# A change to a kernel

A Trainium2 kernel in raw Bass. Each change is traced through the code before it is run; then its result is given, and at the end why.

## The inputs

From the reference program:

~~~python
D_MODEL = 1024
BATCH = 1
SEQ = 512
DEPTH = 1
CHUNK = 64
N_META = 16
SB_HEADS = 4
SB_HEAD_DIM = 64
SB_WIDTH = SB_HEADS * SB_HEAD_DIM
SSM_WIDTH = D_MODEL // 2
SSM_GROUP = 16
SSM_GROUPS = SSM_WIDTH // SSM_GROUP
SSM_STATE = 64
FFN_DIM = ((8 * D_MODEL // 3 + 127) // 128) * 128
CONV_WIDTH = 3
Q_BLOCK = 128
N_BRANCH = 2
IN_WIDTH = 3 * SB_WIDTH + SSM_WIDTH + N_BRANCH * D_MODEL
RMS_EPS = 1e-6
DT_MIN = 1e-3
DT_MAX = 1e-1
A_RE_MAX = -1e-4
kernel_name = "hybrid_stickbreak_s5_convffn"
_drawn_inputs = setup_inputs
def setup_inputs(seed: int = 0) -> dict:
    key = jax.random.key(seed)
    ks = jax.random.split(key, 24)
    f32 = jnp.float32
    nrm = lambda k, shape, s: (jax.random.normal(k, shape, f32) * s).astype(f32)
    n_idx = jnp.arange(SSM_STATE, dtype=f32)
    log_step = jax.random.uniform(ks[8], (DEPTH, SSM_GROUPS), f32,
                                  math.log(DT_MIN), math.log(DT_MAX))
    return {
        "x": nrm(ks[0], (BATCH, SEQ, D_MODEL), 1.0),
        "meta_tokens": nrm(ks[1], (N_META, D_MODEL), 1.0),
        "norm1_g": 1.0 + nrm(ks[2], (DEPTH, D_MODEL), 0.01),
        "w_in": nrm(ks[3], (DEPTH, D_MODEL, IN_WIDTH), D_MODEL ** -0.5),
        "q_norm_g": 1.0 + nrm(ks[4], (DEPTH, SB_HEAD_DIM), 0.01),
        "k_norm_g": 1.0 + nrm(ks[5], (DEPTH, SB_HEAD_DIM), 0.01),
        "ssm_a_re": -0.5 * (1.0 + nrm(ks[6], (DEPTH, SSM_GROUPS, SSM_STATE), 0.01)),
        "ssm_a_im": math.pi * n_idx + nrm(ks[7], (DEPTH, SSM_GROUPS, SSM_STATE), 0.01),
        "ssm_log_step": log_step,
        "ssm_b_re": nrm(ks[9], (DEPTH, SSM_GROUPS, SSM_STATE, SSM_GROUP), (2 * SSM_GROUP) ** -0.5),
        "ssm_b_im": nrm(ks[10], (DEPTH, SSM_GROUPS, SSM_STATE, SSM_GROUP), (2 * SSM_GROUP) ** -0.5),
        "ssm_c_re": nrm(ks[11], (DEPTH, SSM_GROUPS, SSM_GROUP, SSM_STATE), (2 * SSM_STATE) ** -0.5),
        "ssm_c_im": nrm(ks[12], (DEPTH, SSM_GROUPS, SSM_GROUP, SSM_STATE), (2 * SSM_STATE) ** -0.5),
        "ssm_d": nrm(ks[13], (DEPTH, SSM_GROUPS, SSM_GROUP), 1.0),
        "w_glu": nrm(ks[14], (DEPTH, SSM_WIDTH, SSM_WIDTH), SSM_WIDTH ** -0.5),
        "b_glu": nrm(ks[15], (DEPTH, SSM_WIDTH), 0.01),
        "w_attn_proj": nrm(ks[16], (DEPTH, SB_WIDTH, D_MODEL), SB_WIDTH ** -0.5),
        "w_ssm_proj": nrm(ks[17], (DEPTH, SSM_WIDTH, D_MODEL), SSM_WIDTH ** -0.5),
        "w_o": nrm(ks[18], (DEPTH, D_MODEL, D_MODEL), D_MODEL ** -0.5),
        "norm2_g": 1.0 + nrm(ks[19], (DEPTH, D_MODEL), 0.01),
        "w_up": nrm(ks[20], (DEPTH, D_MODEL, 2 * FFN_DIM), D_MODEL ** -0.5),
        "conv_w": nrm(ks[21], (DEPTH, CONV_WIDTH, 2 * FFN_DIM), CONV_WIDTH ** -0.5),
        "conv_b": nrm(ks[22], (DEPTH, 2 * FFN_DIM), 0.01),
        "w_down": nrm(ks[23], (DEPTH, FFN_DIM, D_MODEL), FFN_DIM ** -0.5),
    }
def setup_inputs(seed=0):
    import zlib
    import numpy as np
    out = dict(_drawn_inputs(seed))
    spreads = {}
    factors = {'norm1_g': 8.0,
     'q_norm_g': 8.0,
     'k_norm_g': 8.0,
     'ssm_a_re': 64.0,
     'ssm_a_im': 40.408,
     'ssm_log_step': 40.328,
     'ssm_b_re': 57.776,
     'ssm_b_im': 57.92,
     'ssm_c_re': 57.32,
     'ssm_c_im': 57.576,
     'b_glu': 58.151,
     'norm2_g': 31.598,
     'conv_b': 32.596}
    for name, (base, spread) in spreads.items():
        noise = np.random.default_rng([zlib.crc32(name.encode()), seed]).standard_normal(out[name].shape)
        drawn = base * np.exp(spread * noise) if base else spread * noise
        out[name] = __import__('jax').numpy.asarray(drawn.astype(out[name].dtype))
    for name, factor in factors.items():
        out[name] = (out[name] * factor).astype(out[name].dtype)
    return out
~~~

## The kernel

This version passes the check below. Parts that the changes do not touch are left out, as marked.

~~~python
from contextlib import ExitStack
import concourse.bass as bass
from concourse import mybir
F32 = mybir.dt.float32
F32R = mybir.dt.float32r
BF16 = mybir.dt.bfloat16
ALU = mybir.AluOpType
ACT = mybir.ActivationFunctionType
P = 128
D = 1024
SEQ = 512
META = 16
L = META + SEQ
LATE0 = 12
UNREAD = 2
LL = L - LATE0
HL, HLL = L // 2, LL // 2
KD = D // P
HEADS, DH = 4, 64
SBW = HEADS * DH
SW = 512
GROUPS, GH, ST = 32, 16, 64
# ... lines 23 to 27 left out
NXT = SEQ // P
COL_A = META + 2 * P
XPARTS = ((0, COL_A), (COL_A, L))
T8 = 8
NC = L // T8
RP = PAIRS // 4
ROUNDS = 4
UT = 11
# ... lines 36 to 46 left out
Q_LAST = 512
(S_STEP, S_MAG, S_SIN, S_SINH, S_COS, S_TH, S_LST, S_LRE, S_N, S_FR, S_FI, S_D2, S_D4, S_DEN, S_NR,
 S_T1, S_T2, S_PHI) = range(18)
U_SSM, U_K, U_Q, U_V, U_GATE, U_GLU, U_LAST, U_PROJ, U_WO, U_UP, U_DOWN, U_END = \
# ... lines 51 to 54 left out
KEY0 = (0, 128, 256, 384, 400)
REGIONS = ((0, 0, 0, 12, 256), (0, 244, 1, 128, 256),
# ... lines 57 to 65 left out
SUM_AT = (0, 272)
SUM_COLS = 272 + 144
Q_SPLIT = 256
VALUE_SPANS = ((0, LATE0, Q_SPLIT), (1, Q_SPLIT, L))
VALUE_BANK = (0, 0, 0, 4)
# ... lines 71 to 77 stand in the diff
         16: [("readout", 3)],
         17: [("scores", 0)], 18: [("suffix", 0)], 19: [("values", 0), ("scores", 1)],
         20: [("suffix", 1)], 21: [("values", 1), ("scores", 2), ("gelu", 0)],
         22: [("suffix", 2)], 23: [("values", 2), ("scores", 3), ("gelu", 1)],
         24: [("suffix", 3)], 25: [("values", 3)]}
MOVES = {2: [("u_write", 0)], 3: [("u_write", 1)], 4: [("u_write", 2), ("u_read", 0)],
         5: [("u_write", 3), ("u_read", 1)],
         7: [("rms_write", 0)], 8: [("rms_read", 0)], 9: [("toep", 0)],
         11: [("norm_write", 0)],
         12: [("norm_read", 0), ("u_read", 2), ("toep", 1), ("y_write", 0)],
         14: [("u_read", 3), ("toep", 2), ("y_write", 1)],
         15: [("toep", 3)], 16: [("y_write", 2)], 18: [("y_write", 3)], 19: [("y_read", 0)]}
# ... lines 90 to 96 stand in the diff
def norm_of(i):
    return (True, i, U_K + i) if i < 2 else (False, i - 2, U_Q + i - 2)
def gate_of(unit):
    return GATE_ORDER[unit - U_GATE if unit < U_GLU else unit - U_GATE - 2]
def is_gate(unit):
# ... lines 102 to 104 left out
R_COLS = (slice(0, 3), slice(3, NXT + 1))
def bank_cols(b):
    return slice(BANK_OFF[b], BANK_OFF[b] + BANK_COLS[b])
def shared_queries(region, other):
    return max(region[3], other[3]), min(region[4], other[4])
def hybrid_trunk(nc, x, meta_tokens, norm1_g, w_in, q_norm_g, k_norm_g, ssm_a_re, ssm_a_im,
                 ssm_log_step, ssm_b_re, ssm_b_im, ssm_c_re, ssm_c_im, ssm_d, w_glu, b_glu,
                 w_attn_proj, w_ssm_proj, w_o, norm2_g, w_up, conv_w, conv_b, w_down, out):
    u_dram = nc.dram_tensor("u_dram", (SW, T8, NC), F32, kind="Internal").ap()
# ... lines 114 to 117 left out
    with ctx:
# ... lines 119 to 124 left out
        ps = ctx.enter_context(nc.psum_tensor("ps", [P, 8, 512], F32))
# ... lines 126 to 131 left out
        ident = sb("ident", [P, P])
# ... lines 133 to 140 left out
        cdup = alloc(start, "cdup", [P, 2, 4, 2, ST])
# ... lines 142 to 149 left out
        vT = [gates[:, v_at + i * L:v_at + (i + 1) * L] for i in range(2)]
# ... lines 151 to 158 left out
        v2 = alloc(mix, "v2", [P, 5, HEADS, 2 * DH], F32R)
# ... lines 160 to 164 left out
        ident_bf = alloc(mix, "ident_bf", [P, P], BF16)
        mask = alloc(mix, "mask", [P, P], BF16)
        mask_last = alloc(mix, "mask_last", [P, META], BF16)
# ... lines 168 to 173 left out
        uc = alloc(early, "uc", [P, 2, 2 * RP, NC])
# ... lines 175 to 185 left out
        toep = alloc(early, "toep", [P, 2 * RP, P])
# ... lines 187 to 213 left out
        ql2 = [alloc(heads, f"ql2{i}", [P, LL], F32R) for i in range(2)]
# ... lines 215 to 222 left out
        qh2 = [alloc(scr, f"qh2{i}", [P, LL], F32R) for i in range(2)]
# ... lines 224 to 242 left out
        drained = sem("drained")
# ... lines 244 to 277 left out
        pw_set = sem("pw_set")
# ... lines 279 to 283 left out
        h_dve = sem("h_dve")
# ... lines 285 to 288 left out
        kern_set = sem("kern_set")
# ... lines 290 to 299 left out
        v_t = sem("v_t")
        vh_set = sem("vh_set")
        vl_set = sem("vl_set")
# ... lines 303 to 365 left out
        act_link = sem("act_link")
        dve_link = sem("dve_link")
        pool_link = sem("pool_link")
        def psum2(bank, width, part=slice(0, P)):
            return ps[part, bank:bank + 2, 0:width]
# ... lines 371 to 380 stand in the diff
            if unit < U_V:
                return qT[:, unit - U_Q, 0:LL], HLL
            if unit < U_GATE:
                return vT[unit - U_V], HL
            return gate[gate_of(unit)], HLL
        def map_part(eng, link, r, c, t, n=RP):
            shape = [P, n, T8 + 1, GH]
            t = t[:, 0:n * (T8 + 1) * GH].rearrange("p (r n h) -> p r n h", r=n, h=GH)
            for r0 in range(0, RP, n):
                pr = slice(r * RP + r0, r * RP + r0 + n)
# ... lines 391 to 396 left out
                link(eng.tensor_tensor(o, o, t, ALU.subtract if c else ALU.add))
# ... lines 398 to 410 left out
        def cmul(eng, link, o, a, b, t):
            link(eng.tensor_tensor(o[0], a[0], b[0], ALU.mult))
            link(eng.tensor_tensor(t, a[1], b[1], ALU.mult))
            link(eng.tensor_tensor(o[0], o[0], t, ALU.subtract))
# ... lines 415 to 417 left out
        def move_taps(eng, r):
# ... lines 419 to 422 left out
            for j in range(T8):
                p0 = GH * (T8 - 1 - j)
                eng.dma_start(toep[p0:p0 + GH, :, GH * j:P],
# ... lines 426 to 428 left out
        def _(sp):
            def in_cols(c0):
                return w_in[0].rearrange("(k p) c -> p k c", p=P)[:, :, c0:c0 + P]
            def load(slot, parts):
                at = 0
                for src in parts:
                    n = src.shape[1] * src.shape[2]
                    sp.dma_start(raw[slot][:, at:at + n].rearrange("p (k c) -> p k c", c=src.shape[2]),
                                 src).then_inc(raw_in[slot], 16)
                    at += n
            def halved(src):
                k = src.shape[1]
                return [src[:, 0:(k + 1) // 2, :], src[:, (k + 1) // 2:k, :]]
            def source(unit):
# ... lines 443 to 452 left out
                if unit < U_PROJ:
                    c0 = 2 * P * (unit - U_GLU)
                    return halved(w_glu[0].rearrange("(k p) c -> p k c", p=P)[:, :, c0:c0 + 2 * P])
                if unit < U_WO:
                    c0 = P * (unit - U_PROJ)
                    return [w[0].rearrange("(k p) c -> p k c", p=P)[:, :, c0:c0 + P]
                            for w in (w_attn_proj, w_ssm_proj)]
                c0 = P * (unit - U_WO)
                return halved(w_o[0].rearrange("(k p) c -> p k c", p=P)[:, :, c0:c0 + P])
            def up_source(f, part):
                src = w_up[0].rearrange("(k p) c -> p k c", p=P)
                return halved(src[:, :, bass.ds(f * P + part * FFN, P)])
            def down_source(m, half):
                src = w_down[0].rearrange("(k p) c -> p k c", p=P)[:, half * UT:(half + 1) * UT, :]
# ... lines 467 to 469 left out
            sp.dma_start(xtok[0:META, NXT, :], meta_tokens).then_inc(x_in[NXT], 16)
# ... lines 471 to 489 left out
            for dst, src in rows:
                sp.dma_start(dst, src).then_inc(par_in, 16)
            def u_write(r):
                sp.wait_ge(drained, r + 1)
                sp.dma_start(u_dram[r * P:(r + 1) * P], uy[:, r % 2]).then_inc(u_out[r], 16)
            def u_read(r):
# ... lines 496 to 498 left out
                src = u_dram[r * P:(r + 1) * P].rearrange("(g h) j c -> j h g c", h=GH)
                for j in range(T8):
                    p0 = GH * (T8 - 1 - j)
                    sp.dma_start(uc[p0:p0 + GH, r % 2], src[j]).then_inc(u_in[r], 16)
# ... lines 503 to 531 left out
            def norm_read(_):
                sp.wait_ge(norm_out, 64)
                for i in range(4):
                    w = HL if norm_of(i)[0] else HLL
                    for h in range(2):
                        sp.dma_start(halves(sq[i][h * DH:h * DH + DH, 0:2 * w], w),
                                     norm_dram[2 * i + h, :, 0:w]
                                     .partition_broadcast(DH)).then_inc(norm_in[i], 16)
# ... lines 540 to 557 left out
            def down_load(m):
                for half in range(2):
                    sp.wait_ge(lo_ready, m * 2 + (U_DOWN - 1 + half))
# ... lines 561 to 576 left out
        def _(pool):
# ... lines 578 to 620 left out
            def small():
# ... lines 622 to 628 left out
                link(pool.tensor_scalar(s(S_NR), pw[:, 0, 1, :], 1.0, None, ALU.subtract))
# ... lines 630 to 634 left out
                tt(S_FI, S_T1, S_T2, ALU.subtract)
# ... lines 636 to 640 left out
            def powers():
# ... lines 642 to 645 left out
                pool.nop().then_inc(pw_set, 1)
            def b_factor():
# ... lines 648 to 650 left out
                for g in range(2):
                    part = slice(ST * g, ST * g + ST)
                    link(pool.tensor_copy(bpair[part, :, :, 2 * GH * g:2 * GH * g + GH], bb[part]))
            def input_map(r):
# ... lines 655 to 658 left out
                for r0 in range(0, RP, n):
                    pr = slice(r * RP + r0, r * RP + r0 + n)
# ... lines 661 to 666 left out
            def output_map(r, parts):
                if r >= HOUTS:
                    pool.wait_ge(y_ps, r - HOUTS + 1)
                for c in parts:
                    map_part(pool, link, r, c, pt, RP if r < 2 else RP // 2)
                pool.nop().then_inc(h_pool, 1)
# ... lines 673 to 675 left out
            link(pool.memset(toep[:], 0.0))
# ... lines 677 to 681 left out
            b_factor()
            input_map(0)
            pool.wait_ge(ct_set, 1)
            pool.wait_ge(xt_ps, 2 * KD)
# ... lines 686 to 692 stand in the diff
            output_map(3, (1,))
            input_map(3)
            tri = pt[:, 0:P]
            link(pool.memset(tri, -1.0))
# ... lines 697 to 700 left out
            link(pool.tensor_copy(ident_bf[:], ident[:]))
            link(pool.memset(mask[:], NEG))
            link(pool.affine_select(out=mask[:], in_=mask[:], compare_op=ALU.is_ge, fill=0.0,
                                    base=0, pattern=[[-1, P]], channel_multiplier=1))
            first = Q_LAST - KEY0[4]
            link(pool.memset(mask_last[:], 0.0))
            link(pool.affine_select(out=mask_last[:], in_=mask_last[:], compare_op=ALU.is_ge,
                                    fill=NEG, base=-first, pattern=[[0, META]],
                                    channel_multiplier=1))
            pool.affine_select(out=mask_last[:], in_=mask_last[:], compare_op=ALU.is_gt,
                               fill=NEG, base=first, pattern=[[1, META]],
# ... lines 712 to 736 left out
        def _(act):
            link = linker(act, act_link)
            def split(unit, slot, n):
# ... lines 740 to 742 left out
                act.activation(hi[slot][:, 0:n * P], raw[slot][:, 0:n * P], ACT.Copy)\
# ... lines 744 to 761 left out
            def token_root(part):
# ... lines 763 to 765 left out
                act.activation(rt[:, 2, c], rt[:, 2, c], ACT.Exp, scale=-0.5).then_inc(rt_a, 1)
# ... lines 767 to 772 left out
            def turned_x(part):
                c0, c1 = XPARTS[part]
# ... lines 775 to 793 left out
            act.activation(sm[:, S_SINH, :], sm[:, S_TH, :], ACT.Sin, scale=0.5)\
# ... lines 795 to 799 left out
            for k in range(KD):
                act.activation(xh[:, k], hT[:, k], ACT.Copy, scale=g1[:, k:k + 1])\
                    .then_inc(xh_set, 1)
            def squares(i):
                is_k, t, unit = norm_of(i)
                w = L if is_k else LL
                act.wait_ge(drained, unit + 1)
# ... lines 807 to 810 left out
            def norms(_):
# ... lines 812 to 816 left out
                act.activation(row_r, row_r, ACT.Exp, scale=-0.5).then_inc(rs_a, 1)
            def turns(i):
                if i == 0:
                    act.wait_ge(ang_set, 1)
                    link(act.activation(rot[:, 0], rot[:, 1], ACT.Sin, scale=0.5))
                    act.activation(rot[:, 1], rot[:, 1], ACT.Sin)
                    act.preload_act_table_set("natural_log_exp_and_others")
                    act.activation(rot[:, 0], rot[:, 0], ACT.Square, scale=2.0 ** 0.5)\
                       .then_inc(sin_set, 1)
            def prep(r):
                act.wait_ge(g_t, r + 1)
                for c in range(2):
                    ins = act.activation(win[:, c], ps[:, 4 + c, :], ACT.Copy)
# ... lines 830 to 833 left out
                for g in range(2):
                    for i in range(2):
                        p0 = ST * i + 2 * GH * g
                        ins = act.activation(kern[:].rearrange("h (r i g) c -> h g i r c", i=2, g=2)
                                             [:, g, i],
                                             ps[p0:p0 + GH, 6, 0:RP // 2 * P]
                                             .rearrange("h (r c) -> h r c", c=P), ACT.Copy)
# ... lines 841 to 847 stand in the diff
                act.preload_act_table_set("gelu_apprx_tanh_and_others")
                act.wait_ge(y_ps, r + 1)
                if r:
                    act.wait_ge(y_out[r - 1], 16 * T8)
                act.activation(yg[:].rearrange("p (i g) c -> p g i c", g=2),
                               psum2(6, HL).rearrange("p g (i c) -> p g i c", c=NC),
                               ACT.Gelu_apprx_tanh).then_inc(yg_set, 1)
# ... lines 855 to 860 left out
            def head(h):
# ... lines 862 to 864 left out
                act.activation(k2[h % 2][own, :], kT[own, h // 2], ACT.Copy).then_inc(kh_set, 1)
                for part in (own, other):
                    ins = act.activation(qh2[h % 2][part, :], qT[own, h // 2, 0:LL], ACT.Copy)
                ins.then_inc(qh_set, 1)
            def scores(h):
# ... lines 870 to 872 left out
                for two in (BANKS[0:2], BANKS[2:4]):
# ... lines 874 to 881 left out
                    for b in two:
                        o = bank_cols(b)
                        ins = act.activation(aw[:, o], aw[:, o], ACT.Exp, scale=-1.0)
# ... lines 885 to 890 left out
                for n, b in enumerate(BANKS):
                    act.wait_ge(soft_set, AB * h + n + 1)
                    act.activation(awh[:, bank_cols(b)], aw[:, bank_cols(b)], ACT.Copy)\
                        .then_inc(soft_hi, 1)
            def suffix(h):
# ... lines 896 to 902 left out
                for b in range(AB):
                    act.wait_ge(prob_set, AB * h + b + 1)
                    act.activation(awh[:, bank_cols(b)], aw[:, bank_cols(b)], ACT.Copy)\
# ... lines 906 to 934 left out
            def evacuate(unit):
                if unit < U_HEADS:
                    act.wait_ge(unit_done, unit + 1)
                if unit < U_K:
# ... lines 939 to 944 left out
                    ins.then_inc(drained, 1)
                elif unit < U_HEADS:
# ... lines 947 to 949 left out
                    act.activation(halves(dst, w), psum2(2 * (unit % 2), w), ACT.Copy)\
                        .then_inc(gate_raw if is_gate(unit) else drained, 1)
# ... lines 952 to 960 left out
            def glu_hi(unit):
                act.wait_ge(av_ps, HEADS)
                for mm in range(2):
                    m = 2 * (unit - U_GLU) + mm
                    act.wait_ge(glu_val, m + 1)
                    act.activation(sh[:, m], gt[mm][:], ACT.Copy).then_inc(sh_set, 1)
# ... lines 967 to 989 left out
            def mixed_hi(m):
                act.wait_ge(m_sum, m + 1)
                act.activation(mh[:, m], ma[m % 2][:], ACT.Copy).then_inc(mh_set, 1)
# ... lines 993 to 1002 left out
            for m in range(KD):
# ... lines 1004 to 1007 left out
                act.activation(xh[:, m, 0:LL], hT[:, m, LATE0:L], ACT.Copy,
                               scale=cols[:, COL_N2 + m:COL_N2 + m + 1]).then_inc(zh_set, 1)
# ... lines 1010 to 1017 left out
            act.activation(rb[:, 0:LL], rb[:, 0:LL], ACT.Exp, scale=-0.5).then_inc(r2_a, 1)
            act.preload_act_table_set("silu_and_others")
            def cast_product(f, s):
                act.wait_ge(act_p, f + 1)
                act.activation(ah[:, bass.ds(f, 1), :].rearrange("p a c -> p (a c)"), cv[s][:, 1],
                               ACT.Copy).then_inc(ah_set, 1)
            def up(f, s, tiles=KD):
                for part in range(2):
# ... lines 1026 to 1031 left out
                    act.activation(cv[s][:, part], ut[s][:, part, 2:2 + SEQ], ACT.Identity,
                                   bias=cols[:, bass.ds(m + COL_CB, 1)],
                                   scale=cols[:, bass.ds(m + COL_CW, 1)]).then_inc(cv_a, 1)
# ... lines 1035 to 1047 left out
            def turned(m, s, stored):
# ... lines 1049 to 1051 left out
                act.activation(yt[s][:], ps[:, 4 + s, :].rearrange("p (t c) -> p t c", c=P),
                               ACT.Copy).then_inc(yt_set, 1)
# ... lines 1054 to 1066 left out
            for c in range(2):
                act.wait_ge(yt_ps, KD + c)
                act.activation(yt[1][:, 2 * c:2 * c + 2],
                               ps[:, 5 + c, 0:2 * P].rearrange("p (t c) -> p t c", c=P),
                               ACT.Copy).then_inc(yt_set, 1)
        @block.vector
        def _(dve):
# ... lines 1074 to 1110 left out
            def turned_x(part):
                c0, c1 = XPARTS[part]
                for k in range(1, KD, 2):
                    dve.wait_ge(xt_ps, part * KD + k + 1)
                    dve.tensor_copy(hT[:, k, c0:c1], ps[:, x_bank(part, k), 0:c1 - c0])\
# ... lines 1116 to 1122 left out
            def angles():
# ... lines 1124 to 1128 left out
                link(dve.tensor_scalar(s(S_N), s(S_N), ROUND_MAGIC, None, ALU.subtract))
# ... lines 1130 to 1140 left out
            sr = slice(ROW_STEP, ROW_STEP + PAIRS)
            dve.tensor_copy(stack[sr, 0, :].rearrange("r (g p) -> r g p", g=2),
                            lst[sr].unsqueeze(2).broadcast_to([PAIRS, 2, ST]))\
# ... lines 1144 to 1163 left out
            dve.tensor_tensor(skip_i[:], ident[0:GH, 0:GH].unsqueeze(1)
                              .broadcast_to([GH, GROUPS, GH]),
                              colc[0:GH, ROW_SKIP:ROW_SKIP + GROUPS].unsqueeze(2)
                              .broadcast_to([GH, GROUPS, GH]), ALU.mult)
            for k in range(KD):
                dve.wait_ge(xh_set, k + 1)
                dve.scalar_tensor_tensor(xl[:, k], hT[:, k], g1[:, k:k + 1], xh[:, k].bitcast(F32),
                                         ALU.mult, ALU.subtract).then_inc(x_ready, 1)
# ... lines 1172 to 1177 stand in the diff
            def rounded(o, n):
                link(dve.tensor_scalar(n, o, 1.0 / TWO_PI, ROUND_MAGIC, ALU.mult, ALU.add))
                link(dve.tensor_scalar(n, n, ROUND_MAGIC, None, ALU.subtract))
            def angle(part):
                ang, n = rot[:, 1], rot[:, 0]
# ... lines 1183 to 1203 left out
            def columns(i):
# ... lines 1205 to 1209 left out
                for c in range(2):
                    src = ps[:, 4 + c, :].rearrange("p (r g h) -> p r g h", g=2, h=GH)
                    for g in range(2):
                        part = slice(ST * g, ST * g + ST)
                        ins = dve.tensor_scalar(ct[part, c], src[part, :, g, :], 1.0 - 2.0 * c,
                                                None, ALU.mult)
                ins.then_inc(ct_set, 1)
            def norms(_):
                dve.wait_ge(rs_a, 1)
                newton(row_r, row_v, row_t).then_inc(rows_set, 1)
            def scale(i):
                is_k, tile, _ = norm_of(i)
# ... lines 1222 to 1227 left out
            def prep(r):
# ... lines 1229 to 1232 left out
            def state(r):
                pr = slice(r * RP, (r + 1) * RP)
# ... lines 1235 to 1239 left out
                first, second = mod[:, 0:2], mod[:, 2:4]
# ... lines 1241 to 1246 left out
                dve.tensor_tensor(first, both_in, twice(cos), ALU.mult)
# ... lines 1248 to 1250 left out
                link(dve.tensor_tensor(m[1], m[1], m[2], ALU.subtract))
# ... lines 1252 to 1254 left out
                link(dve.tensor_tensor(first, second, twice(cos), ALU.mult))
                link(dve.tensor_tensor(second, second, twice(sin), ALU.mult))
                if r:
                    dve.wait_ge(y_ps, r)
                def forward(c, op):
                    return dve.tensor_tensor(xst[:, c, :, 1:NC], m[c][:, :, 0:NC - 1],
                                             m[3 - c][:, :, 0:NC - 1], op)
                forward(0, ALU.subtract)
                forward(1, ALU.add).then_inc(st_set, 1)
# ... lines 1264 to 1270 stand in the diff
            def readout(r):
                if r == ROUNDS - 1:
                    head(0)
                    head(1)
            def head(h):
                own, other = halves_of(h)
                dve.wait_ge(kh_set, h + 1)
                dve.tensor_tensor(k2[h % 2][other, :], kT[own, h // 2],
                                  k2[h % 2][own, :].bitcast(F32), ALU.subtract)\
                   .then_inc(kl_set, 1)
                dve.wait_ge(qh_set, h + 1)
                for part in (own, other):
                    ins = dve.tensor_tensor(ql2[h % 2][part, :], qT[own, h // 2, 0:LL],
                                            qh2[h % 2][own, :].bitcast(F32), ALU.subtract)
                ins.then_inc(ql_set, 1)
            def scores(h):
                def soft_part(n):
                    dve.wait_ge(soft_hi, AB * h + n + 1)
                    o = bank_cols(BANKS[n])
                    dve.tensor_tensor(awl[:, o], aw[:, o], awh[:, o].bitcast(F32), ALU.subtract)\
                       .then_inc(soft_lo, 1)
                def later_sums():
# ... lines 1293 to 1295 left out
                    s2, s3, s4 = (aw[:, BANK_OFF[g[0]] + g[1]:][:, 0:g[4] - g[3]]
                                  for g in REGIONS[4:7])
# ... lines 1298 to 1303 left out
                def later_low():
                    dve.wait_ge(later_hi, h + 1)
                    dve.tensor_tensor(lal[:], later[:], lah[:].bitcast(F32), ALU.subtract)\
                       .then_inc(later_lo, 1)
                for n, b in enumerate(BANKS):
# ... lines 1309 to 1317 left out
            def suffix(h):
                if h:
                    att_split(h - 1)
                for b in range(AB):
                    dve.wait_ge(prob_hi, AB * h + b + 1)
                    o = bank_cols(b)
                    dve.tensor_tensor(awl[:, o], aw[:, o], awh[:, o].bitcast(F32), ALU.subtract)\
# ... lines 1325 to 1327 left out
            def values(h):
                dve.wait_ge(av_low, h + 1)
                part = slice(DH * (h % 2), DH * (h % 2) + DH)
                for bank, q0, q1 in VALUE_SPANS:
                    ins = dve.tensor_tensor(att_sum[part, q0 - LATE0:q1 - LATE0],
# ... lines 1333 to 1433 left out
            def product_lo(f, s_):
                dve.wait_ge(ah_set, f + 1)
                at = bass.ds(f, 1)
                dve.tensor_tensor(al[:, at, :].rearrange("p a c -> p (a c)"), cv[s_][:, 1],
                                  ah[:, at, :].bitcast(F32).rearrange("p a c -> p (a c)"),
                                  ALU.subtract).then_inc(al_set, 1)
# ... lines 1440 to 1492 left out
        def _(pe):
# ... lines 1494 to 1501 left out
            def product(slot, tile0, count, bank, width, pair, col0, ready=None, first=0,
                        stride=1, total=None, seen=0, skip=0):
                total = count if total is None else total
                for k in range(count):
                    if ready is not None:
                        pe.wait_ge(ready, seen + first + k + 1)
# ... lines 1508 to 1524 left out
            pe.transpose(ps[:, 0, P:P + KD], gain[:], ident[0:KD, 0:KD]).then_inc(cols_t, 1)
            idle_products(8)
            def turn_x(part, k):
                mine = ((NXT, 0), (0, META), (1, META + P)) if part == 0 else ((2, 0), (3, P))
# ... lines 1529 to 1535 left out
                for i, c0 in mine:
                    n = P if i < NXT else META
                    ins = pe.transpose(ps[:, x_bank(part, k), c0:c0 + n],
                                       xtok[0:n, i, k * P:(k + 1) * P], ident[0:n, 0:n])
# ... lines 1540 to 1560 left out
            def columns(i):
                if i:
                    pe.wait_ge(par_in, 16 * PAR_DMAS)
                    pe.transpose(ps[:, 6, 0:P], stack[:, 1, :], ident[:])
                    n2 = NCOLS - P
                    pe.transpose(ps[:, 6, P:P + n2], stack[0:n2, 2, :], ident[0:n2, 0:n2])\
# ... lines 1567 to 1569 left out
                for c in range(2):
                    for t in range(4):
                        ins = pe.transpose(ps[:, 4 + c, t * P:(t + 1) * P],
                                           cdup[:, c, t].rearrange("p d s -> p (d s)"), ident[:])
                ins.then_inc(cols_t, 1)
            def norms(_):
                pe.wait_ge(sq_ready, 4)
                for c in range(2):
                    for i in range(4):
                        c0 = c * (HL if norm_of(i)[0] else HLL)
                        ins = pe.matmul(ps[NORM_TILE * i:NORM_TILE * (i + 1), 6 + c, 0:HL],
                                        sel[:, i], sq[i][:, c0:c0 + HL],
                                        start=True, stop=True)
                ins.then_inc(ss_ps, 1)
            def prep(r):
                pe.wait_ge(g_ready, r + 1)
                for c in range(2):
                    for i in range(RP):
                        ins = pe.transpose(ps[:, 4 + c, i * P:(i + 1) * P],
# ... lines 1589 to 1596 stand in the diff
                            i = 2 * k + half
                            p0 = ST * half
                            ins = pe.matmul(ps[p0:p0 + 3 * GH, 6, k * P:(k + 1) * P],
                                            bpair[:, c, r * RP + i, :],
                                            hout[r % HOUTS][:, c, i, 0:T8, :]
# ... lines 1602 to 1604 left out
            def state(r):
                pe.wait_ge(win_set, r + 1)
                pe.wait_ge(u_in[r], 16 * T8)
                for g in range(2 * RP):
                    part = slice(ST * (g % 2), ST * (g % 2) + ST)
                    for c in range(2):
                        w0 = (g // 2) * P + ST * (g % 2)
                        ins = pe.matmul(ps[part, 4 + c, (g // 2) * NC:(g // 2 + 1) * NC],
                                        win[:, c, w0:w0 + ST], uc[:, r % 2, g, :],
                                        start=True, stop=True)
                ins.then_inc(st_ps, 1)
            def readout(r):
# ... lines 1617 to 1624 stand in the diff
                        ins = pe.matmul(group_out(g), hout[r % HOUTS][part, c, g // 2, 1:T8 + 1, :]
                                        .rearrange("p i h -> p (i h)"),
                                        xst[part, c, g // 2, :], start=False, stop=c == 1,
                                        skip_group_check=True)
                ins.then_inc(y_ps, 1)
            def group_out(g):
# ... lines 1631 to 1639 stand in the diff
            used_unit = []
            def scores(h):
                pe.wait_ge(kl_set, h + 1)
                pe.wait_ge(ql_set, h + 1)
                for bank in BANKS:
                    if bank == 0:
# ... lines 1646 to 1668 stand in the diff
                return part[:, a:a + q1 - q0]
            def suffix(h):
                for n, b in enumerate(BANKS):
                    pe.wait_ge(soft_lo, AB * h + n + 1)
                    for part in (awh, awl):
                        pe.matmul(ps[:, 4 + b, 0:BANK_COLS[b]], negtri[:], part[:, bank_cols(b)],
                                  start=False, stop=True, skip_group_check=True)
                for a, b in OWN_SUMS:
                    g, behind = REGIONS[a], REGIONS[b]
                    q0, q1 = shared_queries(g, behind)
                    o = g[1] + q0 - g[3]
                    for part in (awh, awl):
                        pe.matmul(ps[:, 4 + g[0], o:o + q1 - q0], negones[:],
                                  soft_cols(part, behind, q0, q1), start=False, stop=True,
                                  skip_group_check=True)
                pe.wait_ge(later_lo, h + 1)
                for a, i in ALL_SUMS:
                    g = REGIONS[a]
                    at = SUM_AT[i]
                    n_ = min(g[4] - g[3], (272, 144)[i])
                    o = g[1] + g[4] - g[3] - n_
                    for part in (lah, lal):
                        ins = pe.matmul(ps[:, 4 + g[0], o:o + n_], negones[:],
                                        part[:, at:at + n_], start=False, stop=True,
                                        skip_group_check=True)
                ins.then_inc(suf_ps, 1)
            def values(h):
                if h == 0:
                    pe.wait_ge(vl_set, 2)
                pe.wait_ge(prob_lo, AB * h + AB)
                for bank, q0, q1 in VALUE_SPANS:
                    mine = [g for g in REGIONS if q0 <= g[3] and g[4] <= q1]
                    for n, g in enumerate(mine):
                        a = BANK_OFF[g[0]] + g[1]
                        for i, ww in enumerate((awh, awl)):
                            ins = pe.matmul(ps[:, VALUE_BANK[h] + bank, g[3] - q0:g[4] - q0],
                                            v2[:, g[2], h, :],
                                            ww[:, a:a + g[4] - g[3]], start=n == 0 and i == 0,
                                            stop=n == len(mine) - 1 and i == 1,
                                            skip_group_check=True)
                ins.then_inc(av_ps, 1)
            steps = {"columns": columns,
                     "norms": norms, "prep": prep, "state": state, "readout": readout,
                     "scores": scores, "suffix": suffix, "values": values, "turn_v": turn_v}
# ... lines 1713 to 1720 stand in the diff
                        or (name, i) == ("columns", 1):
                    for s_, n in used67:
                        pe.wait_ge(s_, n)
                steps[name](i)
                if name == "columns" and i == 0:
                    used45[:] = [(ct_set, 1)]
                if name == "columns" and i == 1:
                    used67[:] = [(cols_set, 1)]
# ... lines 1729 to 1735 stand in the diff
                if name == "state":
                    used45[:] = [(st_read, i + 1)]
                if name == "readout":
                    used67[:] = [(yg_set, i + 1)]
                if name == "values":
                    used45[:] = [(av_sum, i + 1)] if VALUE_BANK[i] == 4 else []
                    used67[:] = []
                    if VALUE_BANK[i] != 4:
                        used_unit[:] = [(av_sum, i + 1)]
            def left(unit):
                if unit < U_GATE:
                    return drained, unit + 1
# ... lines 1748 to 1752 left out
            for unit in range(U_PLAIN):
                for name, i in STEPS.get(unit, []):
                    if name in steps:
                        run(name, i)
            for unit in range(U_PLAIN, U_PROJ):
# ... lines 1758 to 1765 left out
                bank = 2 * slot
# ... lines 1767 to 1776 left out
                else:
                    ready = x_ready if unit == U_PLAIN else None
                    late = U_Q <= unit < U_V or unit >= U_GATE
                    width, col0 = (HLL, LATE0) if late else (HL, 0)
                    ins = product(slot, 0, KD, bank, width, x_pair, col0, ready=ready,
                                  skip=UNREAD if unit >= U_GATE else 0)
                ins.then_inc(unit_done, 1)
                for name, i in STEPS.get(unit, []):
# ... lines 1785 to 1861 left out
            def down(m, s):
# ... lines 1863 to 1866 left out
                for half in range(2):
                    pe.wait_ge(lo_ready, m * 2 + (U_DOWN + 1 + half))
# ... lines 1869 to 1892 left out
            for half in range(2):
                pe.wait_ge(lo_ready, U_END - 1 + half)
# ... lines 1895 to 1910 left out
def kernel(**inputs):
# ... lines 1912 to 1917 left out
    for name in _INS:
        a = _np.ascontiguousarray(inputs[name])
        arrays[f"in_{name}_dram"] = a
        args.append(nc.dram_tensor(f"in_{name}_dram", a.shape, _mybir.dt.from_np(a.dtype),
                                   kind="ExternalInput").ap())
    args.append(nc.dram_tensor("out_0_dram", (1, SEQ, D), F32, kind="ExternalOutput").ap())
    hybrid_trunk(nc, *args)
    return _run(nc, [arrays], core_ids=[0]).results[0]["out_0_dram"]
~~~

## The check

Each version is built for the chip and then run in the instruction-level simulator with its race detector on. The run must end, and the outputs must be finite and agree with the reference within bounds. A version can fail by a data race, a semaphore race, a deadlock, NaN or inf, wrong values, a read of memory that it has not written, or a refusal by the build. The simulator fills memory that was never written with NaN and refuses most reads of bytes that still belong to an earlier tile. The race detector takes semaphore waits and drains, with what follows from them, as order. Queue order serves between TensorE's matmuls and transposes, except in the row-tile case below; on another engine it does not order a compute instruction's write after an earlier compute instruction's read, whatever the distance. It also counts as data races, when nothing orders them, two engines on one PSUM bank and 32-partition quadrant, reads included; two matmuls from different row tiles of one tiling mode into one bank and quadrant; and two Pool instructions in which different Q7 cores both read or both write the same 16 partitions, the cores being counted from each operand's start partition. A wait on an engine's compute instruction covers its earlier compute instructions. Most reads of SBUF or PSUM bytes last written under another tensor's name are refused, padding included.

## Change 1, to the kernel above

~~~diff
--- before.py
+++ after.py
@@ -71,7 +71,7 @@
 STEPS = {0: [("angle", 0)], 1: [("angle", 1)], 2: [("columns", 0), ("angle", 2)],
          3: [("turns", 0)], 4: [("columns", 1), ("turns", 1)],
          5: [("square", 0)], 6: [("square", 1)],
-         7: [("square", 2)], 8: [("square", 3), ("prep", 0)], 9: [("state", 0), ("norms", 0)],
+         7: [("square", 2), ("out_map", 1)], 8: [("square", 3), ("prep", 0)], 9: [("state", 0), ("norms", 0)],
          10: [("prep", 1), ("out_map", 2)], 11: [("readout", 0), ("state", 1)],
          12: [("prep", 2), ("turn_v", 0), ("out_map", 3)] + [("scale", i) for i in range(4)], 13: [("readout", 1), ("state", 2)],
          14: [("prep", 3), ("turn_v", 1)], 15: [("readout", 2), ("state", 3)],
@@ -90,7 +90,7 @@
 WO_FIRST = (6, 3)
 GLU_BANKS = (2, 0, 6, 4)
 NORM_TILE = 32
-TURN_BANK = (4, 4)
+TURN_AT = ((7, 0, 0, 4), (6, 256, 4, 5))
 HOUTS = 3
 ROW_ARE, ROW_AIM, ROW_STEP, ROW_SKIP = 0, 32, 64, 96
 COL_CW, COL_CB, COL_N2, COL_BG, COL_QG, COL_KG, NCOLS = 0, 132, 176, 184, 188, 189, 190
@@ -371,10 +371,10 @@
         def halves_of(h):
             own = DH * (h % 2)
             return slice(own, own + DH), slice(DH - own, P - own)
-        def turned_v(t):
-            return [(k0, k1, ps[:, TURN_BANK[t] + bank, 0:(k1 - k0) * P]
+        def turned_v():
+            return [(k0, k1, ps[:, bank, c0:c0 + (k1 - k0) * P]
                      .rearrange("p (k h d) -> p k h d", h=2, d=DH))
-                    for bank, k0, k1 in ((0, 0, 4), (1, 4, 5))]
+                    for bank, c0, k0, k1 in TURN_AT]
         def unit_tile(unit):
             if unit < U_Q:
                 return kT[:, unit - U_K], HL
@@ -686,7 +686,7 @@
             output_map(0, (0, 1))
             pool.tensor_copy(decay[:, :, 1:NC], sm[:, S_D2, :].unsqueeze(2)
                              .broadcast_to([P, PAIRS, NC - 1])).then_inc(decay_set, 1)
-            output_map(1, (0, 1))
+            output_map(1, (1,))
             input_map(1)
             output_map(2, (1,))
             input_map(2)
@@ -841,7 +841,7 @@
                 ins.then_inc(kern_raw, 1)
             def turn_v(t):
                 act.wait_ge(v_t, t + 1)
-                for k0, k1, src in turned_v(t):
+                for k0, k1, src in turned_v():
                     ins = act.activation(v2[:, k0:k1, 2 * t:2 * t + 2, 0:DH], src, ACT.Copy)
                 ins.then_inc(vh_set, 1)
             def readout(r):
@@ -1172,6 +1172,8 @@
             def out_map(r):
                 if r >= HOUTS:
                     dve.wait_ge(y_ps, r - HOUTS + 1)
+                if r == 1:
+                    dve.wait_ge(pw_set, 1)
                 map_part(dve, link, r, 0, mod_flat)
                 dve.nop().then_inc(h_dve, 1)
             mod_flat = mod[:].rearrange("p i r c -> p (i r c)")
@@ -1264,7 +1266,7 @@
             def turn_v(t):
                 dve.wait_ge(vh_set, t + 1)
                 h = slice(2 * t, 2 * t + 2)
-                for k0, k1, src in turned_v(t):
+                for k0, k1, src in turned_v():
                     ins = dve.tensor_tensor(v2[:, k0:k1, h, DH:2 * DH], src,
                                             v2[:, k0:k1, h, 0:DH].bitcast(F32), ALU.subtract)
                 ins.then_inc(vl_set, 1)
@@ -1589,8 +1591,8 @@
                                            g_in[:, c, i].rearrange("p j h -> p (j h)"), ident[:])
                 ins.then_inc(g_t, 1)
                 pe.wait_ge(h_pool, r + 1)
-                if r >= 2:
-                    pe.wait_ge(h_dve, r - 1)
+                if r:
+                    pe.wait_ge(h_dve, r)
                 for k in range(RP // 2):
                     for c in range(2):
                         for half in range(2):
@@ -1617,8 +1619,10 @@
                 pe.wait_ge(kern_out[r], 16 * T8)
                 pe.wait_ge(st_set, r + 1)
                 for g in range(2 * RP):
-                    pe.matmul(group_out(g), toep[:, g, :], uc[:, r % 2, g, :], start=g < 2,
-                              stop=False, skip_group_check=True)
+                    for half in range(2):
+                        part = slice(ST * half, ST * half + ST)
+                        pe.matmul(group_out(g)[part], toep[:, g, part], uc[:, r % 2, g, :],
+                                  start=g < 2, stop=False, skip_group_check=True)
                 for c in range(2):
                     for g in range(2 * RP):
                         part = slice(ST * (g % 2), ST * (g % 2) + ST)
@@ -1631,9 +1635,11 @@
                 return ps[:, 6 + g % 2, (g // 2) * NC:(g // 2 + 1) * NC]
             def turn_v(t):
                 pe.wait_ge(drained, U_V + t + 1)
-                for kb in range(5):
-                    ins = pe.transpose(ps[:, TURN_BANK[t] + kb // 4, (kb % 4) * P:(kb % 4 + 1) * P],
-                                       vT[t][:, KEY0[kb]:KEY0[kb] + P], ident[:])
+                for bank, c0, k0, k1 in TURN_AT:
+                    for kb in range(k0, k1):
+                        o = c0 + (kb - k0) * P
+                        ins = pe.transpose(ps[:, bank, o:o + P],
+                                           vT[t][:, KEY0[kb]:KEY0[kb] + P], ident[:])
                 ins.then_inc(v_t, 1)
             used45 = [(xt_a, KD), (xt_d, KD)]
             used67 = [(xt_a, KD), (xt_d, KD)]
@@ -1646,23 +1652,27 @@
                         ins.then_inc(z_part, 1)
                         for s_, n in used45:
                             pe.wait_ge(s_, n)
-                    mine = [g for g in REGIONS if g[0] == bank]
-                    for n, (_, c0, kb, q0, q1) in enumerate(mine):
-                        for i, qq in enumerate((qh2, ql2)):
+                    first = True
+                    for _, c0, kb, q0, q1 in [g for g in REGIONS if g[0] == bank]:
+                        if kb == 4:
+                            pe.matmul(ps[:, 4 + bank, c0:c0 + META], ident_bf[:],
+                                      mask_last[:], start=first, stop=False,
+                                      skip_group_check=True)
+                            first = False
+                        elif q0 < KEY0[kb] + P:
+                            n_ = KEY0[kb] + P - q0
+                            pe.matmul(ps[:, 4 + bank, c0:c0 + n_], ident_bf[:],
+                                      mask[:, P - n_:P], start=first, stop=False,
+                                      skip_group_check=True)
+                            first = False
+                    for _, c0, kb, q0, q1 in [g for g in REGIONS if g[0] == bank]:
+                        for qq in (qh2, ql2):
                             ins = pe.matmul(ps[:, 4 + bank, c0:c0 + q1 - q0],
                                             k2[h % 2][:, KEY0[kb]:KEY0[kb] + P],
                                             qq[h % 2][:, q0 - LATE0:q1 - LATE0],
-                                            start=n == 0 and i == 0, stop=False,
+                                            start=first, stop=qq is ql2,
                                             skip_group_check=True)
-                        if kb == 4:
-                            ins = pe.matmul(ps[:, 4 + bank, c0:c0 + META], ident_bf[:],
-                                            mask_last[:], start=False, stop=True,
-                                            skip_group_check=True)
-                        elif q0 < KEY0[kb] + P:
-                            n_ = KEY0[kb] + P - q0
-                            ins = pe.matmul(ps[:, 4 + bank, c0:c0 + n_], ident_bf[:],
-                                            mask[:, P - n_:P], start=False, stop=True,
-                                            skip_group_check=True)
+                            first = False
                 ins.then_inc(z_ps, 1)
             def soft_cols(part, region, q0, q1):
                 a = BANK_OFF[region[0]] + region[1] + q0 - region[3]
@@ -1713,8 +1723,7 @@
             def run(name, i):
                 if name == "scores" and i == 0:
                     pe.wait_ge(masks_set, 4)
-                bank = {"turn_v": TURN_BANK}.get(name, (0,) * 4)[i]
-                if bank == 4 or name in ("prep", "state", "scores") or (name, i) == ("columns", 0):
+                if name in ("prep", "state", "scores") or (name, i) == ("columns", 0):
                     for s_, n in used45 if name != "scores" else ():
                         pe.wait_ge(s_, n)
                 if name in ("norms", "prep", "readout", "scores") \
@@ -1729,7 +1738,7 @@
                 if name == "norms":
                     used67[:] = [(ss_v, 1)]
                 if name == "turn_v":
-                    used45[:] = [(vl_set, i + 1)]
+                    used67.append((vl_set, i + 1))
                 if name == "prep":
                     used45[:] = [(win_set, i + 1)]
                     used67[:] = [(kern_raw, i + 1)]
~~~

### Trace

**1. Hunks in order.**
- `STEPS[7]` gains `("out_map", 1)`, a DVE job.
- `TURN_AT = ((7, 0, 0, 4), (6, 256, 4, 5))` replaces banks 4 and 5 for the value transposes. Key blocks 0-3 go to bank 7 columns 0:512 and block 4 goes to bank 6 columns 256:384.
- `turned_v()` reads from those places.
- Pool's `output_map(1, (1,))` drops component 0.
- ACT and DVE `turn_v` read through `turned_v()`.
- DVE `out_map` waits `pw_set` for r = 1.
- PE `prep` waits `h_dve >= r` for r >= 1.
- PE `readout` splits the Toeplitz matmul into two 64-column halves.
- PE `turn_v` writes through `TURN_AT`.
- `scores` puts the mask matmuls first, with `start=first`.
- `run` drops the `used45` wait for `turn_v`.
- After `turn_v`, `used67.append((vl_set, i + 1))` replaces the `used45` assignment.

**2. `out_map` counts.** DVE now runs `out_map` for r = 1, 2, 3 at units 7, 10 and 12, so `h_dve` reaches 1, 2, 3. PE `prep(1)` at unit 10 waits 1, `prep(2)` at unit 12 waits 2, and `prep(3)` at unit 14 waits 3. Pool still adds one to `h_pool` for each round. Values and waits match.

**3. Inputs of the moved half-map.** Does DVE read the powers before they are written? Pool increments `pw_set` at the end of `powers()`, and `if r == 1: dve.wait_ge(pw_set, 1)` covers it. A Pool `nop` carries that increment, and the body of `powers()` is partly left out, as is that of `small()`. `ct` is DVE's own product from unit 2. The scratch `mod_flat` is first used at unit 7 instead of 10; its allocation line is left out, so an alias with early tiles cannot be decided. No cycle is visible: Pool reaches `powers()` before `output_map(0)`.

**4. Split readout.** PAIRS is 16 (32 groups, two to a pair), so RP = 4 and g runs 0..7. For g = 0, half 0 writes bank 6 partitions 0:64 with start, and half 1 writes 64:128 with start. The Trainium skill's PSUM page says `first_mm` clears the bank over the written quadrants, so the halves clear disjoint quadrants. g = 1 does the same in bank 7. g = 2..7 write other columns, NC = 66 each, without start. The later `hout` matmuls use rows 0:64 for even g into bank 6 and rows 64:128 for odd g into bank 7, so different row tiles do not share a bank. Legal and numerically the same.

**5. Scores.** In each bank the first matmul alone carries `start=True`, now a mask where the bank has one. For key block 0 with q0 = 12, `n_` = 116 and the operand is `mask[:, 12:128]`, as before. Later matmuls add where bits are set and overwrite elsewhere. The mask is added once per region in both versions. A bank with no mask reaches the first `qh2` matmul with `first` still True. The sum order changes only in rounding. `masks_set` is still awaited before `scores(0)`.

**6. Banks 4 and 5 after the move.** `state(2)` at unit 13 waits `used45` = `(win_set, 3)`, set by `prep(2)`. `prep(3)` waits `(st_read, 3)`. `turn_v` no longer touches these banks, so dropping its entry loses nothing.

**7. Banks 6 and 7 before `turn_v(0)`.** At unit 12 PE runs `run("prep", 2)` and then `run("turn_v", 0)`. `prep` waits `used67` = `(yg_set, 1)`, left by `readout(0)`, so ACT's Gelu read of banks 6 and 7 is finished; bank 7 is free. `prep(2)` then writes the kernels to `ps[p0:p0 + 3 * GH, 6, k * P:(k + 1) * P]` for k = 0, 1: bank 6 columns 0:256. It records `used67[:] = [(kern_raw, 3)]`.
ACT reads these from `ps[p0:p0 + GH, 6, 0:RP // 2 * P]` with p0 = `ST * i + 2 * GH * g` = 0, 32, 64, 96, one strip in each quadrant, ending in `ins.then_inc(kern_raw, 1)`.

**8. Does `turn_v(0)` wait for that read?** The two wait lists in `run` name `("prep", "state", "scores")` and `("norms", "prep", "readout", "scores")`, plus `columns`. `turn_v` is in neither, so `used67` is only appended to after it, never awaited before it. Inside `turn_v` the only wait is `pe.wait_ge(drained, U_V + t + 1)`. PE thus issues four transposes to bank 7, then the one for block 4 to bank 6 columns 256:384, all 128 partitions, with nothing requiring `kern_raw >= 3`.

**9. Could `drained` supply the order?** With four SSM units, two K and two Q, U_V = 8, so the threshold is 9, given by evacuating unit 8. Units alternate between two bank pairs (`psum2(2 * (unit % 2), w)`), so unit 10's product already needs unit 8 evacuated. That is before unit 12's `prep(2)` writes the kernels ACT is to read. The increment therefore precedes the kernel read and cannot cover it. Later units from U_GATE up to U_HEADS increment `gate_raw` instead.

**10. Do disjoint columns save it?** Kernels hold 0:256 and the transpose 256:384, so no bytes overlap. But PSUM exclusion is by bank and quadrant: the Trainium skill's PSUM page reports that a TensorE write beside a ScalarE read raises a collision even at disjoint columns. The check counts that as a data race. TensorE order covers only PE's own matmuls.

**11. Second trip.** At unit 14 `prep(3)` is followed by `turn_v(1)`, threshold 10 on `drained`, again met early. ACT's read that gives `kern_raw` 4 is unordered with the bank 6 transpose. `prep(3)` itself waited for `readout(1)`'s `yg_set` 2. The lines between the kernel matmuls and the end of PE `prep` are left out; their visible partner is the `used67` entry, which would be pointless had `prep` itself waited for `kern_raw`.

**12. Afterwards.** `readout(1)` waits `(kern_raw, 3)` and `(vl_set, 1)`, and `readout(2)` waits `(kern_raw, 4)` and `(vl_set, 2)`. The departing side is closed; only the entering side of `turn_v` is open.

**13. Weighing.** Counts, starts and masks hold. The possible alias of `mod` at unit 7 is undecided. The firm fault is the bank 6 transpose of `turn_v(0)` against ACT's read of `prep(2)`'s kernels: same bank, all four quadrants, no semaphore between. The forecast is a data race of the PSUM bank kind.

Verdict before the run: it fails with a data race (chance of passing: 8 in 100).

### Result

The version failed with a data race.

~~~text
PsumBankConflict: PSUM bank conflict (core 0): Activation READ(ps) and the earlier PE WRITE(ps) both use PSUM bank 6, partitions 0-31, and nothing orders them: the earlier instruction is PE instruction #765 and engine Activation is only synchronized with PE instructions through #760.
Prior Instruction I-3631 :  PE Matmult out=[dt.float32@ps_set+3328:[[4096, 128], [1, 128]]] in=[dt.float32@ident_set:[[128, 128], [1, 128]], dt.float32@gates_set+2032:[[8256, 128], [1, 128]]] start_tensor_calc=True stop_tensor_calc=True is_transpose=True tile_size=(128, 128) tile_position=(0, 0)  update:S[v_t]++1
Current Instruction I-1082 : ACT Activation wait:S[kern_out1]>=128 out=[dt.float32@kern_set:[[1024, 16], [512, 2], [1, 128]]] in=[dt.float32@ps_set+3072:[[4096, 16], [1, 256]], 0, 1, 0] func=ActivationFunctionType.Copy 
~~~

## Why change 1 failed

Another version passed the same check. Against the failing version (the hunks that bear on the fault; 3 others are left out):

~~~diff
--- before.py
+++ after.py
@@ -72,9 +72,9 @@
          3: [("turns", 0)], 4: [("columns", 1), ("turns", 1)],
          5: [("square", 0)], 6: [("square", 1)],
          7: [("square", 2), ("out_map", 1)], 8: [("square", 3), ("prep", 0)], 9: [("state", 0), ("norms", 0)],
-         10: [("prep", 1), ("out_map", 2)], 11: [("readout", 0), ("state", 1)],
-         12: [("prep", 2), ("turn_v", 0), ("out_map", 3)] + [("scale", i) for i in range(4)], 13: [("readout", 1), ("state", 2)],
-         14: [("prep", 3), ("turn_v", 1)], 15: [("readout", 2), ("state", 3)],
+         10: [("prep", 1), ("turn_v", 0), ("out_map", 2)], 11: [("readout", 0), ("state", 1)],
+         12: [("prep", 2), ("turn_v", 1), ("out_map", 3)] + [("scale", i) for i in range(4)], 13: [("readout", 1), ("state", 2)],
+         14: [("prep", 3), ("turn_v", 2)], 15: [("readout", 2), ("state", 3)],
          16: [("readout", 3)],
          17: [("scores", 0)], 18: [("suffix", 0)], 19: [("values", 0), ("scores", 1)],
          20: [("suffix", 1)], 21: [("values", 1), ("scores", 2), ("gelu", 0)],
@@ -90,7 +90,7 @@
 WO_FIRST = (6, 3)
 GLU_BANKS = (2, 0, 6, 4)
 NORM_TILE = 32
-TURN_AT = ((7, 0, 0, 4), (6, 256, 4, 5))
+TURN_BANK = 7
 HOUTS = 3
 ROW_ARE, ROW_AIM, ROW_STEP, ROW_SKIP = 0, 32, 64, 96
 COL_CW, COL_CB, COL_N2, COL_BG, COL_QG, COL_KG, NCOLS = 0, 132, 176, 184, 188, 189, 190
@@ -371,10 +371,13 @@
         def halves_of(h):
             own = DH * (h % 2)
             return slice(own, own + DH), slice(DH - own, P - own)
-        def turned_v():
-            return [(k0, k1, ps[:, bank, c0:c0 + (k1 - k0) * P]
-                     .rearrange("p (k h d) -> p k h d", h=2, d=DH))
-                    for bank, c0, k0, k1 in TURN_AT]
+        def turned_v(i):
+            if i == 0:
+                return (v2[:, 4, :, 0:DH], v2[:, 4, :, DH:2 * DH],
+                        ps[:, TURN_BANK, 0:2 * P].rearrange("p (h d) -> p h d", d=DH))
+            h = slice(2 * (i - 1), 2 * i)
+            return (v2[:, 0:4, h, 0:DH], v2[:, 0:4, h, DH:2 * DH],
+                    ps[:, TURN_BANK, :].rearrange("p (k h d) -> p k h d", h=2, d=DH))
         def unit_tile(unit):
             if unit < U_Q:
                 return kT[:, unit - U_K], HL
@@ -1633,13 +1632,12 @@
                 ins.then_inc(y_ps, 1)
             def group_out(g):
                 return ps[:, 6 + g % 2, (g // 2) * NC:(g // 2 + 1) * NC]
-            def turn_v(t):
-                pe.wait_ge(drained, U_V + t + 1)
-                for bank, c0, k0, k1 in TURN_AT:
-                    for kb in range(k0, k1):
-                        o = c0 + (kb - k0) * P
-                        ins = pe.transpose(ps[:, bank, o:o + P],
-                                           vT[t][:, KEY0[kb]:KEY0[kb] + P], ident[:])
+            def turn_v(i):
+                mine = ((0, 4), (1, 4)) if i == 0 else [(i - 1, kb) for kb in range(4)]
+                pe.wait_ge(drained, U_V + (1 if i == 1 else 2))
+                for n, (t, kb) in enumerate(mine):
+                    ins = pe.transpose(ps[:, TURN_BANK, n * P:(n + 1) * P],
+                                       vT[t][:, KEY0[kb]:KEY0[kb] + P], ident[:])
                 ins.then_inc(v_t, 1)
             used45 = [(xt_a, KD), (xt_d, KD)]
             used67 = [(xt_a, KD), (xt_d, KD)]
~~~

PE `prep(2)` writes kernels to bank 6, columns 0:256, and ACT reads them with `ps[p0:p0 + GH, 6, 0:RP // 2 * P]`. `turn_v(0)` follows on PE. Its block 4 entry in `TURN_AT`, `(6, 256, 4, 5)`, writes bank 6 from column 256. `run` never awaits `used67` for `turn_v`, which itself waits only for `drained`.

The addresses fit: 6·512 + 256 = 3328 is the transpose's output and 6·512 = 3072 the ACT read. PE #765 is the fifth instruction after #760, matching four bank 7 transposes and then the bank 6 one. ACT's `kern_out1` wait likely belongs to `prep(2)`. ACT is synchronized only through #760.

The deciding rule is that two engines may not use one PSUM bank and quadrant unordered. The message reports it and the Trainium skill's PSUM page states it, disjoint columns included. A chip would be harmed when the two overlap in time: a collision error, and wrong data in the kernel read.

The repair cures it. `TURN_BANK = 7` and three turns keep every transpose in bank 7, which the kernels never touch. The preceding `prep` on PE awaits bank 7's last readers (`ss_v`, `yg_set`), and the following `readout` awaits `vl_set`. The starting kernel used banks 4 and 5, with the `used45` wait before the transposes.

The trace in hindsight. The forecast was right, and steps 7 and 8 decided it by the reported pair. No step that bears on the fault proves false. Step 3's "instead of 10" holds only for the view `mod_flat`: DVE `state(0)` already uses the tile itself at unit 9, through `first, second = mod[:, 0:2], mod[:, 2:4]`. Recounted: strips at partitions 0, 32, 64 and 96; kernel columns 0:256; threshold U_V + 1 = 9; region 0 mask width 128 − 12 = 116. Step 9's reasoning that unit 10 needs unit 8 evacuated, and step 11's that PE `prep` holds no `kern_raw` wait, rested on left-out lines; for the first turn the result bears out their conclusions, that neither `drained` nor a `kern_raw` wait gave the order, but it does not show what unit 10 waits for. Step 11's second conflict, `turn_v(1)` after `prep(3)`, is not run; the passing version lacks it, its last turn using bank 7 only. The doubt about `mod` aliasing in step 3 is settled for the checker, since the passing version keeps `("out_map", 1)` at unit 7.

To carry over. When a change moves a PSUM write to another bank, list every engine still reading that bank at that point, at other columns too, and find the semaphore wait that orders the write against each. A wait list that is only appended to afterwards protects the next user, not this one.
